# A change to a kernel

A Trainium2 kernel in raw Bass. Each change is traced through the code before it is run; then its result is given, and at the end why.

## The inputs

From the reference program:

~~~python
D_MODEL = 1024
BATCH = 1
SEQ = 256
DEPTH = 2
DEC_BATCH = 1
DEC_SEQ = 512
PAST_LEN = 128
GRID_W = 64
N_MIXERS = 2
N_RET_LAYERS = (DEPTH + 1) // 2
N_NA_LAYERS = DEPTH // 2
RET_HEADS = 4
RET_QK_DIM = D_MODEL // RET_HEADS
RET_V_DIM = 2 * D_MODEL // RET_HEADS
RET_CHUNK = 128
ROPE_THETA = 10000.0
NA_HEADS = 16
NA_HEAD_DIM = D_MODEL // NA_HEADS
NA_MAX_ROWS = 8
NA_WIN_COLS = 16
NA_Q_COLS = 16
NA_BAND_COLS = 32
N_EXPERTS = 16
EC_CAPACITY = 2
D_FF_EXPERT = D_MODEL
PLE_DIM = 256
NORM_EPS = 1e-6
kernel_name = "hybrid_retention_natten_ec_encoder"
F32 = jnp.float32
_drawn_inputs = setup_inputs
def setup_inputs(seed: int = 0) -> dict:
    key = jax.random.key(seed)
    ks = jax.random.split(key, 24)
    def nrm(k, shape, scale):
        return jax.random.normal(k, shape, F32) * scale
    def gain(k, shape):
        return 1.0 + 0.05 * jax.random.normal(k, shape, F32)
    D = D_MODEL
    base_logit = jnp.asarray(np.log(2.0 ** (5 + np.arange(RET_HEADS)) - 1.0), F32)
    return {
        "x_prompt": nrm(ks[0], (BATCH, SEQ, D), 1.0),
        "x_sample": nrm(ks[1], (DEC_BATCH, DEC_SEQ, D), 1.0),
        "p_prompt": nrm(ks[2], (DEPTH, BATCH, SEQ, PLE_DIM), 1.0),
        "p_sample": nrm(ks[3], (DEPTH, DEC_BATCH, DEC_SEQ, PLE_DIM), 1.0),
        "ret_w_in": nrm(ks[4], (N_RET_LAYERS, D, 6 * D), D ** -0.5),
        "ret_decay_logit": base_logit[None, None, :] + nrm(ks[5], (N_RET_LAYERS, 2, RET_HEADS), 0.1),
        "ret_gn_w": gain(ks[6], (N_RET_LAYERS, 2 * D)),
        "ret_w_out": nrm(ks[7], (N_RET_LAYERS, 2 * D, D), (2 * D) ** -0.5),
        "na_w_in": nrm(ks[8], (N_NA_LAYERS, D, 3 * D), D ** -0.5),
        "na_rpb": nrm(ks[9], (N_NA_LAYERS, NA_HEADS, 2 * NA_MAX_ROWS - 1, 2 * NA_WIN_COLS - 1), 0.1),
        "na_w_out": nrm(ks[10], (N_NA_LAYERS, D, D), D ** -0.5),
        "mix_norm": gain(ks[11], (DEPTH, D)),
        "ffn_norm": gain(ks[12], (DEPTH, D)),
        "ple_norm": gain(ks[13], (DEPTH, D)),
        "router_w": nrm(ks[14], (DEPTH, D, N_EXPERTS), D ** -0.5),
        "exp_w_gate": nrm(ks[15], (DEPTH, N_EXPERTS, D, D_FF_EXPERT), D ** -0.5),
        "exp_w_up": nrm(ks[16], (DEPTH, N_EXPERTS, D, D_FF_EXPERT), D ** -0.5),
        "exp_w_down": nrm(ks[17], (DEPTH, N_EXPERTS, D_FF_EXPERT, D), D_FF_EXPERT ** -0.5),
        "ple_w_up": nrm(ks[18], (DEPTH, PLE_DIM, D), PLE_DIM ** -0.5),
        "ple_w_gate": nrm(ks[19], (DEPTH, D, D), D ** -0.5),
        "final_norm": gain(ks[20], (D,)),
    }
def setup_inputs(seed=0):
    import zlib
    import numpy as np
    out = dict(_drawn_inputs(seed))
    spreads = {}
    factors = {'na_rpb': 3.38, 'ple_norm': 3.877}
    for name, (base, spread) in spreads.items():
        noise = np.random.default_rng([zlib.crc32(name.encode()), seed]).standard_normal(out[name].shape)
        drawn = base * np.exp(spread * noise) if base else spread * noise
        out[name] = __import__('jax').numpy.asarray(drawn.astype(out[name].dtype))
    for name, factor in factors.items():
        out[name] = (out[name] * factor).astype(out[name].dtype)
    return out
~~~

## The kernel

This version passes the check below. Parts that the changes do not touch are left out, as marked.

~~~python
from contextlib import ExitStack
import numpy as np
import concourse.bass as bass
from concourse import mybir
ALU = mybir.AluOpType
ACT = mybir.ActivationFunctionType
AX_X = mybir.AxisListType.X
F32 = mybir.dt.float32
F32R = mybir.dt.float32r
BF16 = mybir.dt.bfloat16
U32 = mybir.dt.uint32
P = 128
D = 1024
DT = D // P
SEQ_P, SEQ_S = 256, 512
TOK = SEQ_P + SEQ_S
TT = TOK // P
GROUPS = [(0, SEQ_P), (SEQ_P, SEQ_S)]
HALF = 512
# ... lines 20 to 23 left out
GRID_W = 64
NA_HEADS, NA_DH = 16, 64
QUAD = 4
QUADS = NA_HEADS // QUAD
ROWS_P, ROWS_S = SEQ_P // GRID_W, SEQ_S // GRID_W
COLS_P, COLS_S = P // ROWS_P, P // ROWS_S
# ... lines 30 to 32 left out
WIDE_S, WIDE_P = 3 * COLS_S, 3 * COLS_P
# ... lines 34 to 41 left out
MASKED = -1e30
MOE_USES = ["g0", "u0", "g1", "u1", "y0", "y1"]
RING = 4
NA_KEYS = [(0, 2, 0), (0, 2, 256), (2, 2, 512), (2, 3, 768), (3, 3, 768), (4, 2, 1152)]
MASK_W = 1408
def at(base, per, i):
    return base + i * per if per else base
class Plan:
# ... lines 50 to 52 left out
    def add(self, phase, keys, passes=1):
        places = [place for _, place in keys]
        local = {}
        for key, place in keys:
            local[place] = local.get(place, 0) + 1
            per = places.count(place) if passes > 1 else 0
            self.where[phase, key] = (place, self.count[place] + local[place], per)
        for place, n in local.items():
            self.count[place] += n * passes
    def get(self, phase, key, i):
        place, first, per = self.where[phase, key]
        return place, first, per, at(first, per, i)
class Chain:
    def __init__(self, eng, sem):
        self.eng, self.sem, self.base, self.local, self.i, self.per = eng, sem, 0, 0, 0, 0
    def link(self, ins):
        ins.then_inc(self.sem, 1)
        self.local += 1
        self.eng.wait_ge(self.sem, at(self.base + self.local, self.per, self.i))
    def enter(self, i, per):
        self.base += self.local
        self.local, self.i, self.per = 0, i, per
# ... lines 75 to 78 left out
def chunk_count(phase, c, i=0):
    return {"first": c + 1, "moe": at(c + 9, 12, i), "last": 12 * (EXPERTS - 1) + c - 3,
            "down": 12 * EXPERTS + c - 11}[phase]
def half_count(phase, c, i=0):
# ... lines 83 to 88 left out
    for g, (_, n) in enumerate(GROUPS):
# ... lines 90 to 100 left out
NA_DENSE = {2 * f + half: (("qk", f), (half,)) for f in range(4) for half in range(2)}
NA_DENSE.update({8: (("v", 2), (0, 1)), 9: (("v", 3), (0, 1)), 10: (("v", 4), (0,)), 11: (("v", 4), (1,)),
                 12: (("v", 5), (0,)), 13: (("v", 5), (1,))})
NA_NEXT = [("nqk", f) for f in range(4)] + [("nv", t) for t in range(2)]
# ... lines 105 to 109 left out
    for c, (steps, before) in enumerate(NA_SPLITS):
# ... lines 111 to 115 left out
def na_step(u, more):
    units = na_units()
    n = len(units)
    part = lambda k: units[k] if 0 <= k < n else None
    dense = NA_DENSE.get(u)
    if dense and not more and dense[0][0][0] == "n":
        dense = None
    before = NA_DENSE.get(u - 1)
    ready = before[0] if before and before[1][-1] == 1 and (more or before[0][0][0] != "n") else None
    return part(u), part(u - 2), part(u - 3), part(u - 4), dense, ready
def na_keys(more):
    keys = []
    for u in range(NA_STEPS):
        score, trans, out, close, dense, _ = na_step(u, more)
        if score:
            keys.append(("s", u))
        if trans:
            keys.append(("pt", u - 2))
        if out and out[1] == 0:
            keys.append(("o", out[0]))
        if close and close[1] == QUAD - 1:
# ... lines 137 to 149 stand in the diff
          na_w_in, na_rpb_padded, na_w_out, mix_norm, ffn_norm, ple_norm, router_w, exp_w_gate, exp_w_up,
          exp_w_down, ple_w_up, ple_w_gate, final_norm, rope_cos, rope_sin, row_minus_col, col_mask,
          y_prompt, y_sample):
    ctx = ExitStack()
    with ctx:
        def sb(name, shape, dt=F32):
            return ctx.enter_context(nc.sbuf_tensor(name, shape, dt))
        def sem(name):
            return ctx.enter_context(nc.semaphore(name))
        rows_normed = [nc.dram_tensor(f"rows_normed{l}", [TOK, D], F32, kind="Internal").ap() for l in range(2)]
        rows_summed = [nc.dram_tensor(f"rows_summed{l}", [TOK, D], F32, kind="Internal").ap() for l in range(2)]
        bias_s = nc.dram_tensor("bias_s", [COLS_S, NA_HEADS, RPB_A, WIDE_S], F32, kind="Internal").ap()
        bias_p = nc.dram_tensor("bias_p", [COLS_P, NA_HEADS, A_P, WIDE_P], F32, kind="Internal").ap()
# ... lines 163 to 165 left out
        def put(name, shape, at_kb, dt=F32):
            return nc.alloc_sbuf_tensor_at(name, shape, dt, offset=arena + int(at_kb * KB))
# ... lines 168 to 175 left out
        bias = put("bias", [P, QUAD, 8 * WIDE_S + 4 * WIDE_P], 176)
# ... lines 177 to 197 left out
        m_lt = [put(f"m_lt{l}", [EXPERTS, TOK], 192 + 4 * l) for l in range(2)]
        m_lg = [put(f"m_lg{l}", [P, TT, EXPERTS], 195 + 4 * l) for l in range(2)]
        m_at = [put(f"m_at{l}", [SPREAD, SEQ_S], 192 + 4 * l) for l in range(2)]
        m_af = [put(f"m_af{l}", [P, SEQ_S // P, SPREAD], 194 + 4 * l) for l in range(2)]
        e_w = [put(f"e_w{c}", [P, 2, 2048], kb, F32R) for c, kb in enumerate((16, 74, 176, 16, 32))]
        e_pt = [put(f"e_pt{k}", [P, 2, TOK], 32 + 6 * k, F32R) for k in range(2)]
# ... lines 204 to 213 stand in the diff
        ident = sb("ident", [P, P])
        ident16 = sb("ident16", [P, P], BF16)
        mask = sb("mask", [P, MASK_W], BF16)
        rw_parts = [sb(f"rw_parts{k}", [P, 2, DT, EXPERTS], F32R) for k in range(2)]
        sumsq = sb("sumsq", [P, 8])
# ... lines 219 to 233 left out
        mx = sb("mx", [P, 2])
        nmx = sb("nmx", [P, 2])
        den = sb("den", [P, 2, QUAD])
        rden = sb("rden", [P, QUAD])
        bank = [ctx.enter_context(nc.psum_tensor(f"bank{b}", [P, HALF], F32)) for b in range(8)]
        psum, slot = Plan(8), Plan(12)
# ... lines 240 to 249 left out
        def plan_ple(l):
# ... lines 251 to 258 left out
            psum.add(f"ple{l}", keys)
        def plan_inputs(l):
            psum.add(f"inputs{l}", [(("pt", j), j) for j in range(TT // 2)])
        def halves(t):
            return (0, 1) if t < TT - 1 else (1, 0)
        psum.add("norm0", norm_uses)
        psum.add("ret", psum_keys(ret_keys()), RET_HEADS)
        psum.add("norm1", norm_uses)
# ... lines 267 to 273 stand in the diff
        psum.add("naout", psum_keys([("out", t, f) for f in range(2) for t in range(TT)]))
        psum.add("norm4", norm_uses)
        plan_moe(1)
        plan_inputs(1)
        plan_ple(1)
        for l in range(2):
            slot.add(f"moe{l}", [(c, c) for c in range(12)], EXPERTS)
        chunks = {"ret": [], "ple": [], "na": [], "naout": []}
        for g, (_, n) in enumerate(GROUPS):
            nt = n // P
            chunks["ret"] += [(2, None), (2, ("qk", g, 3)), (1, None), (1, ("v", g, nt - 1)),
# ... lines 285 to 295 left out
        def plan_chunks(phase, kind, passes=1):
# ... lines 297 to 341 left out
        moe_pad = [sem(f"moe_pad{l}") for l in range(2)]
        moe_added = [sem(f"moe_added{l}") for l in range(2)]
        moe_y_free = [sem(f"moe_y_free{l}") for l in range(2)]
        resid_saved = [sem(f"resid_saved{l}") for l in range(2)]
        resid_in = [sem(f"resid_in{t}") for t in range(TT)]
# ... lines 347 to 352 stand in the diff
            if first > 1 or per:
                pe.wait_ge(bank_free[b], at(first - 1, per, i))
            return bank[b], bank_full[b]
        def filled(eng, phase, key, i=0):
            b, _, _, n = psum.get(phase, key, i)
            eng.wait_ge(bank_full[b], n)
            return bank[b], bank_free[b]
        def matmuls_done(eng, phase, key, i=0):
            b, _, _, n = psum.get(phase, key, i)
            eng.wait_ge(bank_full[b], n)
        def drained(eng, phase, key, i=0):
            b, _, _, n = psum.get(phase, key, i)
            eng.wait_ge(bank_free[b], n)
        def split_done(eng, l, phase, c, i=0):
            eng.wait_ge(moe_wl[l], chunk_count(phase, c, i))
        def parts_used(eng, l, phase, c, i=0):
            if c % 2 == 0:
                eng.wait_ge(moe_wused[l], half_count(phase, c, i))
            else:
                matmuls_done(eng, f"{phase}{l}", MOE_USES[c // 2], i)
        def hold(eng):
            eng.sem_inc(held, 1)
        def prompt_ready(eng, key, q):
# ... lines 376 to 381 stand in the diff
        def part_free(eng, phase, end_phase, c, i=0, kind=None, before=0):
            end = chunks[kind or phase][c][1]
            if end is None:
                _, first, per, _ = goes_on.get(phase, c, 0)
                eng.wait_ge(part_used, at(first - before * per, per, i))
            else:
                b, first, per, _ = psum.get(end_phase, end, 0)
                eng.wait_ge(bank_full[b], at(first - before * per, per, i))
        def piece(phase, k, n=2048):
            w = n // pieces_of(phase)
            return slice(k * w, (k + 1) * w)
        def high_of_chunk(act, phase, c, i=0, dst=None, pieces=None):
            n_dmas = chunks[phase.rstrip("01") if phase[0] in "pr" else phase][c][0]
            b, first, per, _ = raw_loads.get(phase, (c, n_dmas - 1), 0)
            for k in pieces or range(pieces_of(phase)):
                if k == 0:
                    act.wait_ge(raw_full[b], at(16 * first, 16 * per, i))
                cols = piece(phase, k)
                nc.scalar.copy((d_parts[:, b, 0, :] if dst is None else dst)[:, cols], raw[:, b, cols]).then_inc(part_h, 1)
        def low_of_chunk(dve, phase, c, i=0, dst=None, pieces=None):
            b = buffer_of(phase, c)
            high, low = (d_parts[:, b, 0, :], d_parts[:, b, 1, :]) if dst is None else dst
            for k in pieces or range(pieces_of(phase)):
                cols = piece(phase, k)
                dve.wait_ge(part_h, splits_n.get(phase, (c, k), i)[3])
# ... lines 407 to 427 left out
        def tile_rows(src, t, order):
            if not order:
                return [(src[t * P:(t + 1) * P, :], resid[:, t, :])]
            rows, cols, first, k = (ROWS_P, COLS_P, 0, t) if t < 2 else (ROWS_S, COLS_S, SEQ_P, t - 2)
# ... lines 432 to 439 left out
        def _(sp):
# ... lines 441 to 461 left out
            for c in range(len(chunks["ret"])):
                if c == 2:
# ... lines 464 to 466 left out
                    sp.dma_start(mask[:], col_mask.bitcast(BF16)).then_inc(const_in, 16)
# ... lines 468 to 488 left out
            def moe_loads(l, *before):
# ... lines 490 to 511 left out
                rows = natural_rows if l else column_rows
# ... lines 513 to 571 left out
        def _(pool):
            chain = Chain(pool, pool_step)
            gains = [mix_norm[0], ffn_norm[0], ple_norm[0], mix_norm[1], ffn_norm[1], ple_norm[1], final_norm]
            def load_gain(n):
                pool.dma_start(gain[:, n % 2, :], gains[n].rearrange("(a d) -> a d", a=1).broadcast_to([P, D]))\
                    .then_inc(gain_in[n % 2], 16)
# ... lines 578 to 596 left out
            def norm(n, l=None, order=0):
                for t in range(TT):
                    root(n, t)
                if l is not None:
                    rows = grid_rows if order else natural_rows
# ... lines 602 to 606 left out
            def mixture(l, order):
                pool.wait_ge(resid_saved[l], 16 * row_dmas(order))
                pool.wait_ge(rows_out[l], 16 * row_dmas(order))
                drained(pool, f"route{l}", "idx")
# ... lines 611 to 616 left out
                def scatter(phase, i, n, rows=m_y):
                    if phase != "down":
                        drained(pool, f"{phase}{l}", "y1", i)
                    chain.link(nc.gpsimd.tensor_copy(idx_out[:], idx_t[:, bass.ds(n, 1)]))
                    if phase == "down":
                        drained(pool, f"{phase}{l}", "y1", i)
                    hold(pool)
                    nc.gpsimd.indirect_dma_start(
                        out=rows_summed[l], out_offset=bass.IndirectOffsetOnAxis(ap=idx_out[:, :], axis=0),
                        in_=rows[:, :], in_offset=None, compute_op=ALU.add).then_inc(moe_added[l], 16)
                    pool.wait_ge(moe_added[l], at(16, 16, n))
# ... lines 628 to 647 left out
            def load_bias(q, g):
                rows, cols, table, w, lo = ((ROWS_P, COLS_P, bias_p, WIDE_P, 8 * WIDE_S),
                                            (ROWS_S, COLS_S, bias_s, WIDE_S, 0))[g]
                for r in range(rows):
                    a = rows - 1 - r
                    src = table[:, bass.ds(q * QUAD, QUAD), a:a + rows, :].rearrange("c h a w -> c h (a w)")
                    pool.dma_start(bias[r * cols:(r + 1) * cols, :, lo:lo + rows * w], src).then_inc(na_bias[g], 16)
            norm(0)
            load_gain(1)
            matmuls_done(pool, "norm0", ("t", TT - 1, 1))
            pool.dma_start(r_gn[:, :], ret_gn_w.broadcast_to([P, 2 * D])).then_inc(gn_in, 16)
            with pool.Fori(0, RET_HEADS) as h:
                chain.enter(h, TT)
                for t in range(TT):
                    pool.wait_ge(ret_var, at(t + 1, TT, h))
                    hold(pool)
                    rsqrt(mv[:, t, 1:2], 1.0, mvr[:, t:t + 1], t).then_inc(ret_rstd, 1)
                chain.leave(RET_HEADS)
# ... lines 666 to 672 stand in the diff
                load_bias(0, g)
            with pool.Fori(0, QUADS - 1) as q:
# ... lines 675 to 680 stand in the diff
        @block.scalar
        def _(act):
            def resid_wait(n, t):
                if n == 0:
                    act.wait_ge(x_in[0 if t < 2 else 1], 16)
                elif n == 1:
                    drained(act, "ret", ("out", 1, 3, 1), RET_HEADS - 1)
                elif n in (2, 5):
                    first = ROWS_P if t < 2 else ROWS_S
# ... lines 690 to 692 left out
                else:
                    drained(act, "naout", ("out", t, 1))
            def squares(n, t):
# ... lines 696 to 700 left out
                nc.scalar.activation(normed(n, t), resid[:, t, :], ACT.Square,
                                     accum_out=sumsq[:, t:t + 1]).then_inc(norm_sq[n], 1)
            def high_columns(n, t, phase, kind):
                for c in range(2):
                    b, _ = filled(act, phase, (kind, t, c))
# ... lines 706 to 714 left out
            nc.scalar.activation(lgt[:, 2, :], lgt[:, 1, :], ACT.Exp, scale=-1.0).then_inc(decay_exp, 1)
            norm(0)
            with act.Fori(0, RET_HEADS) as h:
                for g, (_, n) in enumerate(GROUPS):
# ... lines 719 to 731 left out
                    for t in range(nt):
                        b, done = filled(act, "ret", ("v", g, t), h)
                        nc.scalar.copy(r_v[:, t, :], b[:, :]).then_inc(done, 1)
                    split(5)
                    split(6)
                    def transposed(t):
                        b, _ = filled(act, "ret", ("tr", g, t), h)
# ... lines 739 to 748 left out
            nc.scalar.copy(rw_parts[0][:], rw[:]).then_inc(rw_h, 1)
            def mixture(l, order):
                for k, (a, w) in enumerate(((0, 512), (512, 256))):
                    b, done = filled(act, f"route{l}", f"lt{k}")
                    nc.scalar.copy(m_lt[l][:, a:a + w], b[0:EXPERTS, 0:w]).then_inc(done, 1)
                drained(act, f"route{l}", "logit")
                nc.scalar.activation(m_lg[l][:], m_lg[l][:], ACT.Exp).then_inc(moe_exp[l], 1)
                def high(phase, key, i, dst, c):
                    b, _ = filled(act, phase, key, i)
# ... lines 758 to 809 left out
                def output(phase, f, i, n):
                    b, done = filled(act, f"{phase}{l}", f"y{f}", i)
                    if f == 0 and phase == "down":
                        drained(act, f"last{l}", "u1")
                    elif f == 0:
                        act.wait_ge(moe_y_free[l], at(1, 1, n))
# ... lines 816 to 843 left out
                for j in range(TT // 2):
                    b, _ = filled(act, f"inputs{l}", ("pt", j))
# ... lines 846 to 848 left out
            def embedding(l):
                n, phase = 3 * l + 2, f"ple{l}"
                def up(a, z):
                    for k in range(a, z):
                        t, f = k // 2, k % 2
                        b, done = filled(act, phase, ("u", t, f))
                        nc.scalar.copy(e_us[:, t, f * HALF:(f + 1) * HALF], b[:, :]).then_inc(done, 1)
# ... lines 856 to 874 left out
                for t in range(TT):
# ... lines 876 to 878 left out
                    if l == 0 and t == TT - 1:
                        matmuls_done(act, phase, ("g", t, 1))
                        high_of_chunk(act, "na0", 0)
                    gate(t, 1)
                    if l == 0 and t == TT - 1:
                        high_of_chunk(act, "na0", 1)
# ... lines 885 to 887 left out
                        high_columns(n + 1, t - 1, phase, "T3")
                    squares(n + 1, t)
            norm(1)
            mixture(0, 0)
            embedding(0)
# ... lines 893 to 908 stand in the diff
            def attention(phase, q, i):
                n = len(na_units())
                for u in range(NA_STEPS):
                    score, trans, _, close, _, ready = na_step(u, phase == "na")
                    if ready:
                        product_out(phase, ready, q, i)
                    if trans and u % 2 == 0:
                        w = NA_KEYS[trans[0]][1] * P
                        b, done = filled(act, phase, ("pt", u - 2), i)
                        nc.scalar.copy(n_pt[:, 0, 0:w], b[:, 0:w]).then_inc(done, 1)
                    if score:
                        t, h = score
                        w = NA_KEYS[t][1] * P
                        act.wait_ge(na_max, at(u + 1, n, q))
# ... lines 923 to 928 stand in the diff
                            matmuls_done(act, phase, before, i)
                        high_of_chunk(act, ph, c, i, pieces=[k])
                    if close and close[1] == QUAD - 1:
                        t = close[0]
                        b, done = filled(act, phase, ("tr", t), i)
                        nc.scalar.copy(n_ot[:, bass.ds(q * 2, 2), t * P:(t + 1) * P],
                                       b[:, 0:2 * P].rearrange("p (f n) -> p f n", f=2)).then_inc(done, 1)
            with act.Fori(0, QUADS - 1) as q:
                attention("na", q, q)
            attention("nal", QUADS - 1, 0)
            for t in range(TT):
                drained(act, "nal", ("tr", t))
                nc.scalar.copy(xt[0][:, :, t * P:(t + 1) * P], n_ot[:, :, t * P:(t + 1) * P]).then_inc(na_th, 1)
# ... lines 942 to 948 left out
        def _(pe):
            def transposes(phase, key, srcs, i=0, w=P):
                b, full = fill(pe, phase, key, i)
# ... lines 952 to 954 left out
                last.then_inc(full, 1)
            def product(phase, key, lhs, rhs, i=0, m=P):
                b, full = fill(pe, phase, key, i)
# ... lines 958 to 960 left out
                last.then_inc(full, 1)
            def norm(n):
# ... lines 963 to 967 left out
                for c in range(2):
                    drained(pe, f"norm{n}", ("t", TT - 1, c))
            def part_products(parts, x, phase, keys, tiles, weights_stay, first, last, i=0, done=None, m=P):
                for n, key in enumerate(keys):
                    if first:
                        b, full = fill(pe, phase, key, i)
                    else:
                        b, full = bank[psum.get(phase, key, i)[0]], bank_full[psum.get(phase, key, i)[0]]
# ... lines 976 to 983 left out
                    if last:
                        ins.then_inc(full, 1)
                if not last and done is not None:
                    ins.then_inc(done, 1)
            def chunk_parts(phase, c, i=0, tiles=4, wide=HALF):
                pe.wait_ge(part_l, splits_n.get(phase, (c, pieces_of(phase) - 1), i)[3])
# ... lines 990 to 993 left out
            with pe.Fori(0, RET_HEADS) as h:
                for g, (first, n) in enumerate(GROUPS):
# ... lines 996 to 1004 left out
                    pe.wait_ge(ret_rot, at(2 * g + 2, 4, h))
# ... lines 1006 to 1012 left out
                    for t in range(nt):
                        drained(pe, "ret", ("v", g, t), h)
                        drained(pe, "ret", ("s", g, t), h)
# ... lines 1016 to 1018 left out
                    def gated(t):
                        pe.wait_ge(ret_og, at(first // P + t + 1, TT, h))
# ... lines 1021 to 1036 left out
            def mixture(l):
# ... lines 1038 to 1043 left out
                b, full = fill(pe, f"route{l}", "logit")
# ... lines 1045 to 1049 left out
                b, full = fill(pe, f"route{l}", "aff")
# ... lines 1051 to 1054 left out
                for key, src in (("gate", top_v), ("idx", top_f)):
                    b, full = fill(pe, f"route{l}", key)
                    nc.tensor.transpose(b[0:CAP, 0:SPREAD], src[:, :], ident[0:SPREAD, 0:SPREAD]).then_inc(full, 1)
                def rows(phase, e, n):
# ... lines 1059 to 1062 left out
                def product_of_parts(phase, key, lhs, i):
                    b, full = fill(pe, f"{phase}{l}", key, i)
# ... lines 1065 to 1078 left out
                def expert(phase, i, n):
                    product_of_parts(phase, "g0", m_xt, i)
                    if phase != "first":
                        for f in range(2):
                            if phase == "moe":
                                b, done, _, _ = psum.get(f"first{l}", f"u{f}", 0)
# ... lines 1085 to 1097 left out
                def rows_ready(phase, i=0):
                    for c in range(2):
                        drained(pe, f"{phase}{l}", f"x{c}", i)
# ... lines 1101 to 1112 left out
                for f in range(2):
                    drained(pe, f"last{l}", f"u{f}")
# ... lines 1115 to 1123 left out
            def embedding(l):
# ... lines 1125 to 1127 left out
                def up(a, z):
                    for k in range(a, z):
                        t, f = k // 2, k % 2
                        if f == 0:
                            drained(pe, f"inputs{l}", ("pt", t // 2))
# ... lines 1133 to 1135 left out
                pe.wait_ge(part_l, splits_n.get(phase, (0, 0), 0)[3])
# ... lines 1137 to 1140 left out
                for t in range(TT):
                    for c in range(2):
                        drained(pe, phase, ("T2", t, c))
                    for f in halves(t):
                        for half in range(2):
                            c = 1 + 2 * f + half
                            if t == 0:
                                pe.wait_ge(part_l, splits_n.get(phase, (c, 0), 0)[3])
# ... lines 1149 to 1154 left out
            def embedding_inputs(l):
                pe.wait_ge(p_in[l], 16 * (2 if l else ROWS_P + ROWS_S))
# ... lines 1157 to 1162 left out
            units = na_units()
            def dense(key, halves, phase, parts, i=0):
                kind, n = key
# ... lines 1166 to 1174 left out
            def chunk_of(key, phase, q, i):
                kind, n = key
                if kind == "qk" and n < 2:
                    pe.wait_ge(part_l, at(splits_n.get("na0", (3, 3), 0)[1], splits_n.get("na", (5, 3), 0)[2], q))
# ... lines 1179 to 1181 left out
            for t in range(2):
                for c in range(2):
                    drained(pe, "ple0", ("T3", t, c))
# ... lines 1185 to 1188 left out
            for c in range(2):
                drained(pe, "ple0", ("T3", TT - 2, c))
                drained(pe, "tail3", ("T3", TT - 1, c))
            def attention(phase, q, i):
                for u in range(NA_STEPS):
                    score, trans, out, close, product_now, _ = na_step(u, phase == "na")
                    if u == 0:
                        prompt_ready(pe, ("nqk", 3), q)
                    if u == 3:
                        prompt_ready(pe, ("nv", 1), q)
                    if u == 2 * QUAD:
                        dense(*product_now, phase, chunk_of(product_now[0], phase, q, i), i)
# ... lines 1201 to 1213 stand in the diff
                        transposes(phase, ("pt", v),
                                   [n_p[:, v % 2, k * P:(k + 1) * P] for k in range(NA_KEYS[trans[0]][1])], i)
                    if out:
                        v = u - 3
                        t, h = out
                        k0, nk, _ = NA_KEYS[t]
                        if h == 0:
                            o_bank, o_full = fill(pe, phase, ("o", t), i)
                            if t >= 2:
                                drained(pe, phase, ("v", k0 + nk - 1), i)
                        drained(pe, phase, ("pt", v), i)
                        for k in range(nk):
# ... lines 1226 to 1230 left out
                    if close and close[1] == QUAD - 1:
                        t = close[0]
                        drained(pe, phase, ("o", t), i)
# ... lines 1234 to 1252 left out
        def _(dve):
# ... lines 1254 to 1264 left out
            def low_columns(n, t, phase, kind):
                for c in range(2):
# ... lines 1267 to 1269 left out
                    v.tensor_tensor(xt[1][at_tile], b[:, :].rearrange("p (f n) -> p f n", f=4),
                                    xt[0][at_tile].bitcast(F32), ALU.subtract).then_inc(done, 1)
# ... lines 1272 to 1293 left out
            with dve.Fori(0, RET_HEADS) as h:
                chain.enter(h, 2 + 2 * 6 + TT)
                for g, (first, n) in enumerate(GROUPS):
# ... lines 1297 to 1301 left out
                    if g == 0:
# ... lines 1303 to 1308 left out
                        v.tensor_tensor(r_strip[:, :], a, b2, ALU.subtract).then_inc(strip_arg, 1)
                        dve.wait_ge(strip_arg, h + 1)
                    for j in range(2):
# ... lines 1312 to 1314 left out
                        v.tensor_tensor(t2, b[:, 0:n], sin_t[:, 0:n], ALU.mult).then_inc(done, 1)
# ... lines 1316 to 1371 left out
            def mixture(l, order):
# ... lines 1373 to 1387 left out
                if order:
                    chain.link(v.tensor_copy(m_at[l][:, :], b[0:SPREAD, :]))
                    for g, (e0, n) in enumerate(((0, SEQ_P), (SAMPLE0, SEQ_S))):
                        rows, cols = ((ROWS_P, COLS_P), (ROWS_S, COLS_S))[g]
# ... lines 1392 to 1414 left out
                def low(phase, key, i, parts, c, count):
# ... lines 1416 to 1418 left out
                    v.tensor_tensor(parts[1][:, k, 0:CAP], b[:, 0:4 * CAP].rearrange("p (f n) -> p f n", f=4),
                                    parts[0][:, k, 0:CAP].bitcast(F32), ALU.subtract).then_inc(done, 1)
                def splits(phase, i, *cs):
                    for c in cs:
                        dve.wait_ge(moe_wh[l], chunk_count(phase, c, i))
                        k = c % 12
                        v.tensor_tensor(w_parts[k % RING][:, 1, :], wt[:, k // 2, k % 2 * 2048:k % 2 * 2048 + 2048],
                                        w_parts[k % RING][:, 0, :].bitcast(F32), ALU.subtract).then_inc(moe_wl[l], 1)
                def hidden(phase, f, i):
                    drained(dve, f"{phase}{l}", f"g{f}", i)
# ... lines 1429 to 1466 left out
            def embedding_weights(l):
                low_of(l, 0)
                for j in range(TT // 2):
# ... lines 1470 to 1472 left out
                    v.tensor_tensor(e_pt[1][:, :, s_t], b[:, :].rearrange("p (f n) -> p f n", f=2),
                                    e_pt[0][:, :, s_t].bitcast(F32), ALU.subtract).then_inc(done, 1)
            def embedding(l):
                n, phase = 3 * l + 2, f"ple{l}"
                def gated(t, k):
                    f, u = halves(t)[k], 2 * t + k
                    cols = slice(f * HALF, (f + 1) * HALF)
                    drained(dve, phase, ("u", t, f))
                    drained(dve, phase, ("g", t, f))
                    v.tensor_tensor(e_us[:, t, cols], e_sig[:, k, :], e_us[:, t, cols], ALU.mult).then_inc(ple_gated[l], 1)
# ... lines 1483 to 1492 left out
                for t in range(TT):
# ... lines 1494 to 1499 left out
                    if l == 0 and t == TT - 1:
                        low_of_chunk(dve, "na0", 1)
# ... lines 1502 to 1507 left out
            mixture(0, 0)
            embedding_weights(0)
            embedding(0)
            units = na_units()
# ... lines 1512 to 1529 stand in the diff
                    if ready:
                        product_out(phase, ready, i)
                    if close and close[1] == QUAD - 1:
                        t = close[0]
                        b, done = filled(dve, phase, ("o", t), i)
                        chain.link(v.reciprocal(rden[:], den[:, t % 2, :]))
                        v.tensor_tensor(n_o[:, t % 2, :].rearrange("p (h d) -> p h d", h=QUAD),
                                        b[:, 0:256].rearrange("p (h d) -> p h d", h=QUAD),
                                        rden[:].rearrange("p (h a) -> p h a", a=1).broadcast_to([P, QUAD, NA_DH]),
                                        ALU.mult).then_inc(done, 1)
                    for ph, c, k, _ in na_pieces(u - 1, phase == "na"):
                        low_of_chunk(dve, ph, c, i, pieces=[k])
# ... lines 1542 to 1571 stand in the diff
            for t in range(TT):
                dve.wait_ge(na_th, t + 1)
                s_t = slice(t * P, (t + 1) * P)
                v.tensor_tensor(xt[1][:, :, s_t], n_ot[:, :, s_t], xt[0][:, :, s_t].bitcast(F32), ALU.subtract)\
                    .then_inc(na_tl, 1)
            for f in range(2):
# ... lines 1578 to 1580 left out
                for t in range(TT):
                    b, done = filled(dve, "naout", ("out", t, f))
                    r = resid[:, t, f * HALF:(f + 1) * HALF]
                    v.tensor_tensor(r, r, b[:, :], ALU.add).then_inc(done, 1)
# ... lines 1585 to 1588 left out
def shape_constants():
# ... lines 1590 to 1599 left out
    mask = np.concatenate([window(ROWS_P, COLS_P, 0, 0, 2), window(ROWS_P, COLS_P, 1, 0, 2),
# ... lines 1601 to 1620 left out
    for name, rows in (("y_prompt", SEQ_P), ("y_sample", SEQ_S)):
        args.append(nc.dram_tensor(name, (1, rows, D), F32, kind="ExternalOutput").ap())
# ... lines 1623 to 1625 left out
~~~

## The check

Each version is built for the chip and then run in the instruction-level simulator with its race detector on. The run must end, and the outputs must be finite and agree with the reference within bounds. A version can fail by a data race, a semaphore race, a deadlock, NaN or inf, wrong values, a read of memory that it has not written, or a refusal by the build. The simulator fills memory that was never written with NaN and refuses most reads of bytes that still belong to an earlier tile.

## Change 1, to the kernel above

~~~diff
--- before.py
+++ after.py
@@ -137,13 +137,14 @@
             keys.append(("tr", close[0]))
         if dense and dense[1][0] == 0:
             keys.append(dense[0])
-    place = {"s": [0, 1], "pt": [2, 3], "o": [4, 5], "tr": [6]}
+    place = {"s": [0, 1], "pt": [2, 3], "o": [4, 5], "tr": [4, 5]}
     seen = {}
     out = []
     for k in keys:
-        n = seen.get(k[0], 0)
-        seen[k[0]] = n + 1
-        banks = place.get(k[0], [7])
+        kind = k[0] if k[0] in place else "dense"
+        n = seen.get(kind, 0)
+        seen[kind] = n + 1
+        banks = place.get(kind, [6, 7])
         out.append((k, banks[n % len(banks)]))
     return out
 def build(nc, x_prompt, x_sample, p_prompt, p_sample, ret_w_in, ret_decay_logit, ret_gn_w, ret_w_out,
@@ -204,10 +205,11 @@
         e_p = put("e_p", [P, TT, PLE], 44)
         e_us = put("e_us", [P, TT, D], 50)
         e_sig = put("e_sig", [P, 2, HALF], 90)
-        n_qk = put("n_qk", [P, 4, TOK], 48)
+        n_qk = [put(f"n_qk{k}", [P, 4, TOK], kb, F32R) for k, kb in enumerate((48, 188))]
         n_v = put("n_v", [P, TT, 256], 60)
         n_ot = put("n_ot", [P, DT, TOK], 66)
         n_s = put("n_s", [P, 2, 3 * P], 90)
+        n_b = put("n_b", [P, 2, 3 * P], 93)
         n_p = put("n_p", [P, 2, 3 * P], 168)
         n_pt = put("n_pt", [P, 2, 3 * P], 171)
         n_o = put("n_o", [P, 2, 256], 174)
@@ -267,7 +269,7 @@
         plan_moe(0)
         plan_inputs(0)
         plan_ple(0)
-        psum.add("na0", [(k, 7) for k in NA_NEXT])
+        psum.add("na0", [(k, 6 + n % 2) for n, k in enumerate(NA_NEXT)])
         psum.add("tail3", [(("T3", TT - 1, c), 4 + c) for c in range(2)])
         psum.add("na", na_keys(True), QUADS - 1)
         psum.add("nal", na_keys(False))
@@ -347,6 +349,7 @@
         p_in = [sem(f"p_in{l}") for l in range(2)]
         ple_add = [sem(f"ple_add{l}") for l in range(2)]
         ple_gated = [sem(f"ple_gated{l}") for l in range(2)]
+        na_high, na_mask = sem("na_high"), sem("na_mask")
         na_bias, na_max, na_exp = [sem(f"na_bias{g}") for g in range(2)], sem("na_max"), sem("na_exp")
         def fill(pe, phase, key, i=0):
             b, first, per, _ = psum.get(phase, key, i)
@@ -376,6 +379,10 @@
             per = psum.get("na", key, 0)[2]
             b, first, _, _ = psum.get("na0", key, 0)
             eng.wait_ge(bank_free[b], at(first, per, q))
+        def high_count(phase, key, i):
+            kind, k = key
+            first = {"na0": 0, "na": 4 if kind == "qk" else 8, "nal": 4 + 8 * (QUADS - 1)}[phase]
+            return at(first + k + 1, 8 if phase == "na" else 0, i)
         def raw_free(eng, phase, c, i=0):
             _, _, _, n = splits_n.get(phase, (c, pieces_of(phase) - 1), i)
             eng.wait_ge(part_l, n)
@@ -666,7 +673,6 @@
             norm(1, 0, 0)
             mixture(0, 0)
             embedding(0)
-            load_gain(4)
             pool.wait_ge(bias_table, 16 * (COLS_S + COLS_P))
             matmuls_done(pool, "ple0", ("g", TT - 1, 0))
             for g in range(2):
@@ -675,6 +681,8 @@
                 for g, last_unit in enumerate((2 * QUAD - 1, TT * QUAD - 1)):
                     drained(pool, "na", ("s", last_unit), q)
                     load_bias(q + 1, g)
+            matmuls_done(pool, "nal", ("s", TT * QUAD - 1))
+            load_gain(4)
             norm(4, 1, 1)
             mixture(1, 1)
             embedding(1)
@@ -893,16 +901,20 @@
             def product_out(phase, key, q, i=0):
                 kind, k = key
                 a, w = (0, SEQ_P) if kind[0] == "n" else (SEQ_P, SEQ_S)
-                if kind[-1] == "k" and k < 2:
-                    b, done = filled(act, phase, key, i)
-                    nc.scalar.mul(n_qk[:, k, a:a + w], b[:, 0:w], NA_DH ** -0.5).then_inc(done, 1)
+                if kind[-1] == "k":
+                    b, _ = filled(act, phase, key, i)
+                    if k < 2:
+                        nc.scalar.mul(n_qk[0][:, k, a:a + w], b[:, 0:w], NA_DH ** -0.5).then_inc(na_high, 1)
+                    else:
+                        nc.scalar.copy(n_qk[0][:, k, a:a + w], b[:, 0:w]).then_inc(na_high, 1)
                 elif kind[-1] == "v" and k % 2 == 0:
                     b, done = filled(act, phase, key, i)
                     nc.scalar.copy(n_v[:, k, :], b[:, 0:256]).then_inc(done, 1)
             for f in range(2):
                 product_out("na0", ("nqk", f), 0)
             high_of_chunk(act, "na0", 2)
-            matmuls_done(act, "na0", ("nqk", 3))
+            for f in range(2, 4):
+                product_out("na0", ("nqk", f), 0)
             high_of_chunk(act, "na0", 3)
             high_columns(3, TT - 1, "tail3", "T3")
             product_out("na0", ("nv", 0), 0)
@@ -923,6 +935,7 @@
                         if u >= 2:
                             matmuls_done(act, phase, ("pt", u - 2), i)
                         nc.scalar.activation(n_p[:, u % 2, 0:w], n_s[:, u % 2, 0:w], ACT.Exp, bias=nmx[:, u % 2:u % 2 + 1],
+                                             scale=-1.0,
                                              accum_out=den[:, t % 2, h:h + 1]).then_inc(na_exp, 1)
                     for ph, c, k, before in na_pieces(u, phase == "na"):
                         if k == 0:
@@ -1201,13 +1214,14 @@
                         drained(pe, phase, ("qk", 3), i)
                     if score:
                         t, h = score
-                        k0, nk, m0 = NA_KEYS[t]
+                        k0, nk, _ = NA_KEYS[t]
                         b, full = fill(pe, phase, ("s", u), i)
                         a = h % 2 * NA_DH
-                        nc.tensor.matmul(b[:, 0:nk * P], ident16[:, :], mask[:, m0:m0 + nk * P], start=True, stop=False)
-                        nc.tensor.matmul(b[:, 0:nk * P], n_qk[a:a + NA_DH, h // 2, t * P:(t + 1) * P],
-                                         n_qk[a:a + NA_DH, 2 + h // 2, k0 * P:(k0 + nk) * P],
-                                         start=False, stop=True).then_inc(full, 1)
+                        for qk, kk in ((0, 0), (1, 0), (0, 1)):
+                            last = nc.tensor.matmul(b[:, 0:nk * P], n_qk[qk][a:a + NA_DH, h // 2, t * P:(t + 1) * P],
+                                                    n_qk[kk][a:a + NA_DH, 2 + h // 2, k0 * P:(k0 + nk) * P],
+                                                    start=(qk == kk == 0), stop=(kk == 1))
+                        last.then_inc(full, 1)
                     if trans:
                         v = u - 2
                         pe.wait_ge(na_exp, at(v + 1, len(units), q))
@@ -1512,18 +1526,40 @@
             def product_out(phase, key, i=0):
                 kind, k = key
                 a, w = (0, SEQ_P) if kind[0] == "n" else (SEQ_P, SEQ_S)
-                if kind[-1] == "k" and k >= 2:
+                if kind[-1] == "k":
                     b, done = filled(dve, phase, key, i)
-                    v.tensor_copy(n_qk[:, k, a:a + w], b[:, 0:w]).then_inc(done, 1)
+                    dve.wait_ge(na_high, high_count(phase, key, i))
+                    high, low = (x[:, k, a:a + w] for x in n_qk)
+                    if k < 2:
+                        v.scalar_tensor_tensor(out=low, in0=b[:, 0:w], scalar=NA_DH ** -0.5, in1=high.bitcast(F32),
+                                               op0=ALU.mult, op1=ALU.subtract).then_inc(done, 1)
+                    else:
+                        v.tensor_tensor(low, b[:, 0:w], high.bitcast(F32), ALU.subtract).then_inc(done, 1)
                 elif kind[-1] == "v" and k % 2 == 1:
                     b, done = filled(dve, phase, key, i)
                     v.tensor_copy(n_v[:, k, :], b[:, 0:256]).then_inc(done, 1)
+            for f in range(2):
+                product_out("na0", ("nqk", f))
             low_of_chunk(dve, "na0", 2)
             for f in range(2, 4):
                 product_out("na0", ("nqk", f))
             low_of_chunk(dve, "na0", 3)
             low_columns(3, TT - 1, "tail3", "T3")
             product_out("na0", ("nv", 1))
+            def masked(u, q):
+                t, h = units[u]
+                g = int(t >= 2)
+                if h == 0 and t in (0, 2):
+                    n_dmas = (ROWS_P, ROWS_S)[g]
+                    dve.wait_ge(na_bias[g], at(16 * n_dmas, 16 * n_dmas, q))
+                k0, nk, m0 = NA_KEYS[t]
+                rows, cols, wide_, lo = ((ROWS_P, COLS_P, WIDE_P, 8 * WIDE_S),
+                                         (ROWS_S, COLS_S, WIDE_S, 0))[g]
+                bb = bias[:, h, lo:lo + rows * wide_].rearrange("p (r k c) -> p k r c", r=rows, c=cols)
+                rel = k0 - t + 1
+                by_row = lambda x: x.rearrange("p (k r c) -> p k r c", k=nk, c=cols)
+                v.tensor_tensor(by_row(n_b[:, u % 2, 0:nk * P]), by_row(mask[:, m0:m0 + nk * P]), bb[:, rel:rel + nk],
+                                ALU.add).then_inc(na_mask, 1)
             def attention(phase, q, i):
                 for u in range(NA_STEPS):
                     score, trans, _, close, _, ready = na_step(u, phase == "na")
@@ -1542,30 +1578,25 @@
                     if score:
                         t, h = score
                         g = int(t >= 2)
-                        if h == 0 and t in (0, 2):
-                            n_dmas = (ROWS_P, ROWS_S)[g]
-                            dve.wait_ge(na_bias[g], at(16 * n_dmas, 16 * n_dmas, q))
-                        k0, nk, _ = NA_KEYS[t]
-                        rows, cols, wide_, lo = ((ROWS_P, COLS_P, WIDE_P, 8 * WIDE_S),
-                                                 (ROWS_S, COLS_S, WIDE_S, 0))[g]
-                        bb = bias[:, h, lo:lo + rows * wide_].rearrange("p (r k c) -> p k r c", r=rows, c=cols)
-                        rel = k0 - t + 1
+                        if u == 0:
+                            masked(u, q)
+                        w = NA_KEYS[t][1] * P
                         b, done = filled(dve, phase, ("s", u), i)
                         if u >= 2:
                             dve.wait_ge(na_exp, at(u - 1, len(units), q))
-                        scored = n_s[:, u % 2, 0:nk * P].rearrange("p (k r c) -> p k r c", k=nk, c=cols)
-                        scores = b[:, 0:nk * P].rearrange("p (k r c) -> p k r c", k=nk, c=cols)
-                        v.tensor_tensor(scored, scores, bb[:, rel:rel + nk], ALU.add).then_inc(done, 1)
-                        drained(dve, phase, ("s", u), i)
-                        chain.link(v.tensor_reduce(mx[:, u % 2:u % 2 + 1], n_s[:, u % 2, 0:nk * P], AX_X, ALU.max))
-                        v.tensor_scalar(nmx[:, u % 2:u % 2 + 1], mx[:, u % 2:u % 2 + 1], -1.0, None, ALU.mult)\
-                            .then_inc(na_max, 1)
+                        dve.wait_ge(na_mask, at(u + 1, len(units), q))
+                        hold(dve)
+                        v.tensor_tensor_reduce(out=n_s[:, u % 2, 0:w], in0=b[:, 0:w], in1=n_b[:, u % 2, 0:w], scale=-1.0,
+                                               scalar=-3 * MASKED, op0=ALU.add, op1=ALU.min,
+                                               accum_out=nmx[:, u % 2:u % 2 + 1]).then_inc(na_max, 1)
+                        if u + 1 < len(units):
+                            masked(u + 1, q)
                     if trans and u % 2 == 1:
                         w = NA_KEYS[trans[0]][1] * P
                         b, done = filled(dve, phase, ("pt", u - 2), i)
                         v.tensor_copy(n_pt[:, 1, 0:w], b[:, 0:w]).then_inc(done, 1)
             with dve.Fori(0, QUADS - 1) as q:
-                chain.enter(q, len(units) + TT)
+                chain.enter(q, TT)
                 attention("na", q, q)
                 chain.leave(QUADS - 1)
             attention("nal", QUADS - 1, 0)
~~~

### Trace

1. The hunks in order.
 - `na_keys`: "tr" moves from bank 6 to banks 4 and 5; dense keys alternate over 6 and 7.
 - Buffers: `n_qk` becomes two F32R tensors at 48 and 188 KB; `n_b` is new at 93 KB.
 - `psum.add("na0", ...)` alternates banks 6 and 7.
 - Semaphores `na_high` and `na_mask` are added, with `high_count`.
 - Pool: `load_gain(4)` moves after the `nal` scores.
 - Scalar: `product_out` writes `n_qk[0]` for all four k and increments `na_high`; two more calls for `na0`; Exp gets `scale=-1.0`.
 - PE: the mask matmul and one fp32 product become three F32R products.
 - Vector: `product_out` makes low parts; `masked` adds mask and bias into `n_b`; add, max and negate become one `tensor_tensor_reduce`; `chain.enter` takes `TT`.

2. Dense banks. Do the `na0` counts still line up with `prompt_ready`, which uses `at(first, per, q)` with the bank of "na0"? The dense keys of "na" are 4 qk, 4 v and 6 of `NA_NEXT`, 14 in all, so 7 per bank. `NA_NEXT` starts at index 8, which is even, so `nqk0` is in bank 6 and `nqk3` in bank 7, as in "na0" (index 0 and 3). In "na0" each bank has 3 uses, `nqk3` the second in bank 7. In an "na" pass bank 7 has 7 uses, `nqk3` the sixth. The count after pass 0 is 3 + 6 = 9 beyond the base, and base + 2 + 7 is also 9. It closes.

3. Banks 4 and 5. For tile t, `o` and `tr` both take 4 + t % 2. `o(t)` opens at step 4t+3 and `tr(t)` at step 4t+7, where `out` is unit 4t+4, so `o(t+1)` takes the other bank. PE has `drained(pe, phase, ("o", t), i)` before the transposes, and `o(t+2)` comes at step 4t+11. Plan order and issue order agree.

4. Space. `WIDE_S` is 48 and `WIDE_P` 96, so `bias` is 4 × (384 + 384) × 4 = 12288 bytes, from 176 to 188 KB. `n_qk[1]` is 4 × 768 × 4 = 12288 bytes, from 188 to 200 KB. `n_b` is 3072 bytes, from 93 to 96 KB. `e_w[2]` covers 176 to 192 KB, which overlaps `n_qk[1]` by 4 KB. Does the last gate product read it after Vector writes? Vector waits for the bank_full of `nqk`, issued on PE after the embedding's products. The Trainium skill's TensorE page says MATMULs start and complete in program order, so those reads are over. Where `gain` lies is left out, so the moved load cannot be placed fully.

5. `na_high` counts. "na0" gives 1 to 4. In pass q, qk gives 5 to 8 plus 8q and nqk 9 to 12 plus 8q; three passes end at 28. "nal" starts at 4 + 24 = 28. The order qk before nqk follows `NA_DENSE`. The counts agree. Each dense qk bank gets one `done`, now from Vector, after its own wait on `na_high`, so Scalar's read of the bank precedes the release.

6. Score arithmetic. `start=(qk == kk == 0)` is true only for the pair (0, 0); the next two accumulate. Both operands are F32R at partition 0 or 64. The reduce writes −(score + n_b), and its minimum with 3e30 gives −max. Exp with scale −1 and bias `nmx` gives exp(score − max). `in0` is the single PSUM tensor input, which the PSUM page allows. The values are right.

7. `n_b` order. `masked(0)` increments `na_mask` to 1, unit 0 waits for 1, then `masked(1)` gives 2, and so on through `len(units)` = 24 per pass. `chain.enter(q, TT)` matches one reciprocal link per tile, six per pass. These counts hold.

8. Score banks. The old add ended `.then_inc(done, 1)`, where `done` is `bank_free` of bank 0 or 1. Who releases the bank now? The new code fetches `b, done = filled(dve, phase, ("s", u), i)`, then issues the reduce with `.then_inc(na_max, 1)` alone. `masked` increments only `na_mask`. `hold(dve)` increments only `held`. In the Vector loop, the printed lines and the hunk run on from `if ready` through the "pt" copy; the other `done` names there belong to "o", "pt" and the dense keys, and `low_of_chunk` is unchanged.

9. Could Scalar make the release instead? After `act.wait_ge(na_max, at(u + 1, n, q))` come the `pt` wait, the Exp with `.then_inc(na_exp, 1)`, the weight pieces, and on a closing unit the "tr" copy with its own `done`, of bank 4 or 5. None touches bank 0 or 1. Pool only waits: `drained(pool, "na", ("s", last_unit), q)`. No printed line of either loop makes the release, and no added line does.

10. The trip by hand, q = 0. Let bank 0 have C earlier uses, all released, and bank 1 C'.
 - u = 0: `fill` waits `bank_free[0]` ≥ C, passes; scores are written, the reduce runs, `na_max` is 1, Exp runs.
 - u = 1: the same with bank 1 and C'.
 - u = 2: place 2 % 2 = 0, the second local use, first = C + 2. `fill` has `pe.wait_ge(bank_free[b], at(first - 1, per, i))`, so PE waits for C + 1. `bank_free[0]` is still C.
 - PE stops there. At step 2, the transpose of unit 0 follows the score in PE order and is never issued.
 - Vector at u = 2 waits for the bank_full of bank 0 from unit 2, which PE would raise. Scalar waits for the "pt" of unit 0, also PE's.
 - Pool waits for unit 7's release, which would need four uses of bank 1 released.

11. Could another use of banks 0 and 1 raise the count meanwhile? "naout" and "norm4" also come after the attention on PE, Scalar and Vector, so no later producer can reach them. The stall is permanent on every schedule.

12. Could something fail sooner? Unit 0 and unit 1 have `n_b` and `n_s` slots of their own. `masked(2)` rewrites slot 0, read by unit 0's reduce; Vector waited for `na_mask` ≥ 2 before unit 1, and the skill describes Vector's queue as strict FIFO, so `masked(1)` was finished after that reduce. No earlier race is shown.

13. Weighing. Bank rotation, counts, arithmetic and visible overlaps close. The lost release of the score banks is certain: the first pass of the attention should stop at its third unit, with PE waiting on `bank_free[0]`. `gain`'s place remains unseen, and at most possible. The forecast is a deadlock.

Verdict before the run: it deadlocks (chance of passing: 4 in 100).

### Result

The version deadlocked.

~~~text
DeadlockException: Deadlock detected!
simulate(): machine quiescent with 12 timeline(s) still parked — deadlock:
  Core 0: PE waits for ACT, ACT waits for PE.
  The program has branches, so an instruction said to be still to come may never run.
  Core 0: PE is stuck at I-5317 (Matmult, kernel.py:1221): bank_free0 (Sem108) is 56 and must be >= 57. ACT I-2508 (TensorCopy, kernel.py:761) would add 1, but comes 276 instructions after I-2012, where ACT is stuck; 14 more instructions would add to it.
  Core 0: ACT is stuck at I-2012 (TensorCopy, kernel.py:930): bank_full2 (Sem102) is 52 and must be >= 53. PE I-5327 (Matmult, kernel.py:967) would add 1, but comes 6 instructions after I-5317, where PE is stuck; 38 more instructions would add to it.
  Core 0: DVE is stuck at I-9221 (EventSemaphore, just before kernel.py:1589): bank_full0 (Sem100) is 57 and must be >= 58. PE I-5276 (Matmult, kernel.py:1221) adds 1 on each pass of its loop, and PE is stuck in that loop at I-5317; 38 more instructions would add to it.
  Core 0: PL is stuck at I-10460 (FusedRegOps, just before kernel.py:661): bank_free1 (Sem109) is 56 and must be >= 60. AC
~~~

## Trying a fix

Steps 8 and 10 found it: PE's wait at I-5317, `bank_free0` 56 against 57, is unit 2's `fill`, missing unit 0's release. The reduce must supply that `done`; Scalar can wait on the same count through `drained`, so one increment serves both.

~~~diff
--- before.py
+++ after.py
@@ -932,5 +932,5 @@
                         t, h = score
                         w = NA_KEYS[t][1] * P
-                        act.wait_ge(na_max, at(u + 1, n, q))
+                        drained(act, phase, ("s", u), i)
                         if u >= 2:
                             matmuls_done(act, phase, ("pt", u - 2), i)
@@ -1589,5 +1589,5 @@
                         v.tensor_tensor_reduce(out=n_s[:, u % 2, 0:w], in0=b[:, 0:w], in1=n_b[:, u % 2, 0:w], scale=-1.0,
                                                scalar=-3 * MASKED, op0=ALU.add, op1=ALU.min,
-                                               accum_out=nmx[:, u % 2:u % 2 + 1]).then_inc(na_max, 1)
+                                               accum_out=nmx[:, u % 2:u % 2 + 1]).then_inc(done, 1)
                         if u + 1 < len(units):
                             masked(u + 1, q)
~~~

Each score use again gives one release, so the waits of PE and Pool close. Scalar's count stays safe: unit u + 2 releases the same bank only after `na_exp` of unit u, and across passes Vector's last "pt" copy follows the last Exp. `na_max` is left idle. The remaining risk is a fault behind the stall, above all the left-out place of `gain` or an overlap of `n_qk[1]`. The patch itself adds little risk. Chance of passing: 82 in 100.

The patched version passed the check.

The run confirms that the release on the reduce and Scalar's wait on the same count end the stall, with the rest of the change kept; neither edit was run alone, and the patched version was not run on a chip. The patch cures the fault and adds no ordering for Scalar: the reduce that met Scalar's old wait also meets the new one. `na_max` stays declared with no printed use; that it is idle rests partly on left-out lines. The printed lines show no second place to mend.

## Why change 1 failed

The rule comes from the code: a refill of a bank waits in `fill` for the previous use's `bank_free` increment. Before the change the add's `.then_inc(done, 1)` protected the score banks. By the code the missing increment would leave the same waits unmet on a chip, so it would hang there too (not run).

The trace in hindsight. The forecast of the trace was right. Step 8 decided it, by finding that `done` is fetched and never used; step 10's blocked wait and step 9's search for another release are borne out.

Step 13 claims more than the trace checked in "visible overlaps close": step 4 tested only `e_w[2]`. `n_b`, 93 to 96 KB, also lies on the last KB of `e_sig`, 90 to 94 KB, and `n_qk[1]`, 188 to 200 KB, on the `m_lt`, `m_lg`, `m_at` and `m_af` buffers from 192 KB.

Step 2 follows `nqk3` alone. With two dense banks the wait for `nv1` counts bank 7 only, while `nv0` is in bank 6; that is safe because PE's fill for `qk` 0, at step 0, already waits for the release of `nv0`.

Step 12's conclusion is borne out, since the patched version keeps that order and passed the race detector, though FIFO order alone does not state that the earlier reduce had completed. Step 4's gate order and `gain`'s place rest on left-out lines. The patched version keeps those layouts and passed.

To carry over. When several instructions are fused into one, list every semaphore that the removed ones incremented, and check that the fused instruction, or a later one, still raises each count that any engine, its own included, still waits on, bank releases above all.
